# A change to a kernel

A Trainium2 kernel in Tile. Each change is traced through the code before it is run; then its result is given, and at the end why.

## The inputs

From the reference program:

~~~python
D_MODEL = 1024
BATCH = 1
SEQ = 512
DEPTH = 1
GRID_W = 64
PLE_DIM = 256
ATT_HEADS = 8
ATT_KV_HEADS = 2
HEAD_DIM = 128
Q_BLOCK = 128
ROPE_THETA = 10000.0
DN_HEADS = 8
DN_DK = 128
DN_DV = 128
CONV_K = 5
CHUNK = 64
EPS = 1e-6
ATT_W = ATT_HEADS * HEAD_DIM
KV_W = ATT_KV_HEADS * HEAD_DIM
DN_KW = DN_HEADS * DN_DK
DN_VW = DN_HEADS * DN_DV
IN_SIZES = (ATT_W, KV_W, KV_W, ATT_W,
            DN_KW, DN_KW, DN_VW, 2 * DN_HEADS, 2 * DN_HEADS, DN_VW,
            D_MODEL, D_MODEL)
IN_W = ATT_W + 2 * KV_W + ATT_W + 2 * DN_KW + DN_VW + 4 * DN_HEADS + DN_VW + 2 * D_MODEL
CTX_LEN = 256
GLA_HEADS = 4
GLA_DK = 64
GLA_DV = 128
GLA_WIDTH = GLA_HEADS * GLA_DV
GATE_RANK = 16
GATE_NORMALIZER = 16.0
POOL_WINDOWS = (2, 4, 8, 16)
POOL_GROUP = 128
POOL_WIDTH = POOL_GROUP * len(POOL_WINDOWS)
MIX_WIDTH = GLA_WIDTH + POOL_WIDTH
Q_COLS = GLA_HEADS * GLA_DK
K_COLS = GLA_HEADS * GLA_DK
V_COLS = GLA_WIDTH
G_COLS = GLA_WIDTH
A_COLS = 2 * GATE_RANK
OFF_K = Q_COLS
def setup_inputs(seed=0):
    out = dict(first_inputs(seed))
    for name, value in second_inputs(seed + 1).items():
        if name != "x":
            out[name + "_2"] = value
    return out
def setup_inputs(seed=0):
    import zlib
    import numpy as np
    out = dict(_drawn_inputs(seed))
    spreads = {}
    factors = {'q_norm': 7.639,
     'k_norm': 8.0,
     'ple_norm': 3.0,
     'norm1_g_2': 3.633,
     'b_decay_2': 3.991,
     'gla_norm_g_2': 23.201,
     'pool_scale_2': 15.747,
     'dn_norm': 5.037,
     'norm_post': 3.817,
     'norm2_g_2': 8.0}
    for name, (base, spread) in spreads.items():
        noise = np.random.default_rng([zlib.crc32(name.encode()), seed]).standard_normal(out[name].shape)
        drawn = base * np.exp(spread * noise) if base else spread * noise
        out[name] = __import__('jax').numpy.asarray(drawn.astype(out[name].dtype))
    for name, factor in factors.items():
        out[name] = (out[name] * factor).astype(out[name].dtype)
    return out
~~~

## The kernel

This version passes the check below. Parts that the changes do not touch are left out, as marked.

~~~python
import math
from contextlib import ExitStack
import numpy as np
import concourse.bass as bass
import concourse.tile as tile
from concourse import mybir
F32 = mybir.dt.float32
F32R = mybir.dt.float32r
I32 = mybir.dt.int32
AF = mybir.ActivationFunctionType
OP = mybir.AluOpType
AX = mybir.AxisListType
PSUM = bass.MemoryType.PSUM
DRAM = bass.MemoryType.DRAM
S, D, P = 512, 1024, 128
NT, NK = S // P, D // P
EPS = 1e-6
BIG = 1.0e30
def _consts():
    t = np.arange(P)
    f = np.float32
    blocks = {}
# ... lines 23 to 31 left out
    same = (t[:, None] // 64) == (t[None, :] // 64)
# ... lines 33 to 57 left out
        at = 0
# ... lines 59 to 64 left out
CONSTS, COFF = _consts()
class Kernel:
    def __init__(self, tc, A, dbg=None):
        self.tc, self.nc, self.A, self.dbg = tc, tc.nc, A, dbg
        self.uid = 0
    def nm(self, s):
        self.uid += 1
        return f"{s}_{self.uid}"
    def sb(self, pool, shape, tag, dt=F32, bufs=None):
        kw = {} if bufs is None else {"bufs": bufs}
        return pool.tile(shape, dt, tag=tag, name=self.nm(tag), **kw)
    def bank(self, tag="mm"):
        if tag == "mm":
            self.nm_ += 1
            tag = self.mmtags[self.nm_ % len(self.mmtags)]
        return (self.ps if tag in ("mm", "mx", "tp") else self.ps2).tile([P, 512], F32, tag=tag, name=self.nm("ps" + tag), bufs=self.psb[tag])
    def split(self, src, pool, shape, tag, lo_eng=None, scale=None, hi_eng=None, bufs=None):
        nc = self.nc
        hi = self.sb(pool, shape, tag + "h", F32R, bufs)
        lo = self.sb(pool, shape, tag + "l", F32R, bufs)
        nc.scalar.activation(hi, src, AF.Copy)
        self.last_lo = (lo_eng or nc.vector).tensor_tensor(lo, src, hi.bitcast(F32), op=OP.subtract)
        return hi, lo
    def load_w(self, view, c0, n, kt=NK, lo="v"):
        nc = self.nc
        hi = self.wp.tile([P, NK, 256], F32R, tag="wh", name=self.nm("wh"), bufs=self.whb)
        lo_t = self.wp.tile([P, NK, 256], F32R, tag="wl", name=self.nm("wl"), bufs=self.whb)
        for k in range(0, kt, 4):
            ks = slice(k, min(k + 4, kt))
            raw = self.wp.tile([P, 4, 256], F32, tag="wr", name=self.nm("wr"), bufs=self.wrb)
            r = raw[:, :ks.stop - k, :n]
            self.last_w = nc.sync.dma_start(r, view[:, ks, c0:c0 + n])
            nc.scalar.activation(hi[:, ks, :n], r, AF.Copy)
            eng = nc.gpsimd if lo == "m" and (k or self.lo_pool) else nc.vector
            eng.tensor_tensor(lo_t[:, ks, :n], r, hi[:, ks, :n].bitcast(F32), op=OP.subtract)
        if self.side:
            with self.tc.issue_after(self.last_w.ins):
                for _ in range(self.rate):
                    next(self.side, None)
        return hi, lo_t
    def mm3(self, out, terms):
        nc = self.nc
        n = 3 * len(terms)
        i = 0
        for ah, al, bh, bl in terms:
            for x, y in ((ah, bh), (ah, bl), (al, bh)):
                nc.tensor.matmul(out, x, y, start=i == 0, stop=i == n - 1)
                i += 1
    def proj_T(self, w, j, xs, m=128, kt=NK):
        ps = self.bank()
        c = slice(j * P, j * P + m)
        self.mm3(ps[:m, :], [(w[0][:, k, c], w[1][:, k, c], xs[k][0], xs[k][1]) for k in range(kt)])
        return ps
    def proj_tok(self, out, w, xs, t, n=256, kt=NK, ks=None):
        c = slice(t * P, (t + 1) * P)
        self.mm3(out, [(xs[k][0][:, c], xs[k][1][:, c], w[0][:, k, :n], w[1][:, k, :n]) for k in ks or range(kt)])
    def cst(self, name):
        part, o, n = COFF[name]
        return self.ct[part][:, o:o + n]
    def vcol(self, name, k=0, n=1):
        return self.vc[:, self.vcols[name] + k:self.vcols[name] + k + n]
    def bcast_row(self, pool, ap, n, tag):
        t = self.sb(pool, [P, n], tag)
        self.nc.sync.dma_start(t, bass.AP(tensor=ap.tensor, offset=ap.offset, ap=[[0, P], [1, n]]))
        return t
    def tok_stats(self, out, src, scale=1.0):
        junk = self.sb(self.jp, [P, 1024], "junk", mybir.dt.bfloat16)
        w = src.shape[-1]
        self.nc.scalar.activation(junk[:, :w], src, AF.Square, accum_out=out, scale=scale)
    def rpow(self, out, src, mul, p):
        nc = self.nc
        n = src.shape[-1]
        tmp = self.sb(self.jp, [P, 64], "rp", bufs=2)
        nc.vector.tensor_scalar(tmp[:, :n], src, mul, EPS, op0=OP.mult, op1=OP.add)
        self.last_pow = nc.gpsimd.tensor_tensor(out, tmp[:, :n], (self.chalf if p > 0 else self.cmhalf)[:, :n], op=OP.pow)
    def load_cst(self, part):
        n = CONSTS[part].shape[1]
        t = self.sb(self.cp, [P, n] if part == "cst" else [P, CONSTS["cst2"].shape[1]], "cst" if part == "cst" else "csth")
        self.nc.sync.dma_start(t[:, :n], self.A[part])
        self.ct[part] = t
    def setup(self, cp):
        nc, A = self.nc, self.A
        self.xs = []
        def load_x(t):
            xt = self.sb(self.xp, [P, D], "x0", bufs=4)
            nc.sync.dma_start(xt, A["x"][0, t * P:(t + 1) * P, :])
            self.xs.append(xt)
        load_x(0)
        load_x(1)
        self.chalf = cp.tile([P, 64], F32, name="chalf")
        self.cmhalf = cp.tile([P, 64], F32, name="cmhalf")
        nc.gpsimd.memset(self.chalf, 0.5)
        nc.gpsimd.memset(self.cmhalf, -0.5)
        rows = self.sb(self.wp, [P, S], "gth", bufs=2)[:, :P]
        self.vcols = {}
        n = 0
        for name, cnt in (("norm_pre", 8), ("dn_norm", 1), ("norm1_g_2", 8), ("norm2_g_2", 8), ("gla_norm_g_2", 1), ("pool_scale_2", 4)):
            src = A[name]
            (nc.scalar if n < 24 else nc.sync).dma_start(rows[n:n + cnt], src[0].rearrange("(r c) -> r c", c=P))
            self.vcols[name] = n
            n += cnt
        load_x(2)
        load_x(3)
        self.ct = {}
        for part in ("cst", "cst1"):
            self.load_cst(part)
        ps = self.bank("tp")
        nc.tensor.transpose(ps[:, :n], rows[:n, :], self.cst("ident")[:n, :n])
        self.vc = cp.tile([P, P], F32, name="vcols")
        nc.vector.tensor_copy(self.vc[:, :n], ps[:, :n])
        self.dnw = cp.tile([P, 1], F32, name="dnw")
        nc.vector.tensor_scalar(self.dnw, self.vcol("dn_norm"), 0.5, None, op0=OP.mult)
        rows2 = self.sb(self.wp, [P, S], "gth", bufs=2)[:, :P]
        nc.sync.dma_start(rows2[:120], A["conv_w"][0].rearrange("j (r c) -> (j r) c", c=P))
        ps = self.bank("tp")
        nc.tensor.transpose(ps[:, :120], rows2[:120, :], self.cst("ident")[:120, :120])
        self.cw = cp.tile([P, 5, 24], F32, name="cw")
        nc.vector.tensor_scalar(self.cw, ps[:, :120].rearrange("p (j r) -> p j r", j=5), 0.5, None, op0=OP.mult)
    def phase0(self):
        nc, A = self.nc, self.A
        xs = self.xs
        ss = self.sb(self.cp, [P, NT], "ss0")
        r = self.sb(self.cp, [P, NT], "r0")
        for t in range(NT):
            c = slice(t, t + 1)
# ... lines 190 to 193 left out
        for k in range(NK):
            ps = self.bank("tp")
            for t in range(NT):
                nc.tensor.transpose(ps[:, t * P:(t + 1) * P], xs[t][:, k * P:(k + 1) * P], self.cst("ident"))
            w = self.vcol("norm_pre", k)
            hi = self.sb(self.hp, [P, S], f"hTh{k}", F32R)
            lo = self.sb(self.hp, [P, S], f"hTl{k}", F32R)
            nc.scalar.activation(hi, ps, AF.Copy, scale=w)
            nc.vector.scalar_tensor_tensor(lo, ps, w, hi.bitcast(F32), op0=OP.mult, op1=OP.subtract)
            self.hT.append((hi, lo))
    def dn_gates(self):
        nc, A = self.nc, self.A
        cp = self.dc
        w = self.load_w(self.w_in, 5632, 32)
        ps = self.proj_T(w, 0, self.hT, m=32)
        bdT = self.sb(self.wp, [32, S], "gth", bufs=2)
        nc.scalar.activation(bdT, ps[:32], AF.Copy)
        ps = self.bank("tp")
        for t in range(NT):
            nc.tensor.transpose(ps[:, t * 32:t * 32 + 32], bdT[:, t * P:(t + 1) * P], self.cst("ident")[:32, :32])
        bd = self.sb(cp, [P, NT, 2, 16], "bd")
        nc.vector.tensor_copy(bd, ps[:, :128].rearrange("p (t a b) -> p t a b", t=NT, a=2))
        self.beta = self.sb(cp, [P, NT, 16], "beta")
        nc.scalar.activation(self.beta, bd[:, :, 0], AF.Tanh, scale=0.5)
        nc.vector.tensor_scalar(self.beta, self.beta, 0.5, 0.5, op0=OP.mult, op1=OP.add)
        al = self.bcast_row(cp, A["a_log"], 16, "al")
        dtb = self.bcast_row(cp, A["dt_bias"], 16, "dtb")
        ce = self.sb(cp, [P, 64], "ce")
        nc.gpsimd.memset(ce, math.e)
        ea = self.sb(cp, [P, 16], "ea")
        with self.tc.issue_after(self.last_pow.ins):
            nc.gpsimd.tensor_tensor(ea, ce[:, :16], al, op=OP.pow)
        z = self.sb(cp, [P, NT, 16], "z")
# ... lines 227 to 254 left out
        self.grow = self.dp.tile([64, P], F32, name="grow")
        nc.sync.dma_start(self.grow, gT)
    def softplus_tail(self, z, ce):
        nc = self.nc
# ... lines 259 to 286 left out
        th = self.sb(self.qp, [P, S], "cv_t", bufs=2)
        nc.scalar.activation(th, y, AF.Tanh)
        v = lambda x: x.rearrange("p (t e) -> p t e", t=NT)
        nc.vector.scalar_tensor_tensor(out, v(th), 1.0, v(y), op0=OP.add, op1=OP.mult)
    def turn4(self, src):
        ps = self.bank("tp")
        for t in range(NT):
            self.nc.tensor.transpose(ps[:, t * P:(t + 1) * P], src[:, t], self.cst("ident"))
        return ps
    def dn_pair(self, g):
        hd = [self.sb(self.qp, [P, NT, 6, P], "hd", bufs=3) for _ in range(2)]
        vT = [self.sb(self.qp, [P, NT, P], "vT", bufs=2) for _ in range(2)]
        for c0, ch, dst in ((3584, 8, [x[:, :, 0] for x in hd]), (2560, 0, [x[:, :, 1] for x in hd]), (4608, 16, vT)):
            w = self.load_w(self.w_in, c0 + g * 256, 256, lo="m")
            for j in range(2):
                self.conv_silu(self.proj_T(w, j, self.hT), ch + g * 2 + j, dst[j])
        for j in range(2):
            self.dn_head(g * 2 + j, hd[j], vT[j])
# ... lines 305 to 322 left out
        be = self.beta.rearrange("p t (d h) -> p t d h", d=2)[:, :, :, h]
        nc.vector.tensor_tensor(sc, be, rc[:, :, None].to_broadcast([P, NT, 2]), op=OP.mult)
        nc.vector.tensor_scalar(ns, sc, -1.0, None, op0=OP.mult)
        rows = self.sb(self.qp, [P, NT, 2, P], "rows", bufs=1)
        g0 = self.grow
        nc.sync.dma_start(rows, bass.AP(tensor=g0.tensor, offset=g0.offset + h * P, ap=[[0, P], [16 * P, NT], [8 * P, 2], [1, P]]))
# ... lines 329 to 354 left out
    def dn_solve(self, vp):
        nc = self.nc
        M = vp.tile([P, 64, 64], F32, name="slvM")
# ... lines 358 to 376 left out
    def xblk(self, x, d, b):
        return x.rearrange("g (i j) -> i g j", i=64)[:, d * 64 + b * 32:d * 64 + b * 32 + 32]
# ... lines 379 to 431 left out
    def scan_load(self, vp, g):
        nc = self.nc
        G = 2
        hd = {}
        early = self.scn0 if g % 2 == 0 else None
        def tiles(ts):
            for t in ts:
                hd[t] = self.sb(early or vp, [P, G, 6, P], "hdl", bufs=2 if early else 6)
                for i in range(G):
                    nc.sync.dma_start(hd[t][:, i], self.spill[g * G + i][:, t])
        tiles((0, 3))
        T = []
# ... lines 444 to 459 left out
    def sbank(self):
        self.nb += 1
        return self.bank(("dn", "mx", "dn", "ad")[self.nb % 4])
    def scan_step(self, vp, g, step, d):
        nc = self.nc
        G = 2
        hd, T, o, St, wrote = self.scn[g]
        r4 = lambda x: x[:, :G * P].rearrange("p (h e) -> p h e", h=G)
        H = slice(g * G, g * G + G)
# ... lines 469 to 476 left out
        if first:
            R = vt
        else:
# ... lines 480 to 482 left out
            R = self.sb(vp, [P, G, P], "R", bufs=4)
# ... lines 484 to 526 left out
    def scan_norm(self, vp, g):
        nc = self.nc
        G = 2
        o = self.scn.pop(g)[2]
        H = slice(g * G, g * G + G)
# ... lines 532 to 555 left out
        rows = {}
# ... lines 557 to 615 left out
    def att_q(self, g):
        nc = self.nc
        ss = self.sb(self.tp, [P, NT, 2], "ssaq", bufs=2)
        r = self.sb(self.tp, [P, NT, 2], "raq", bufs=2)
        w = self.load_w(self.w_in, g * 256, 256, lo="m")
        q = self.rope_pair(w, "q_norm", ss, lambda: [self.sb(self.ap, [P, 2, 2, P], tag, bufs=n) for tag, n in (("ra", 4), ("rb", 2))])
        fl = lambda x: x.rearrange("p a b -> p (a b)")
        nc.vector.tensor_scalar(r, ss, 1.0, EPS * P, op0=OP.mult, op1=OP.add)
        self.last_pow = nc.gpsimd.tensor_tensor(fl(r), fl(r), self.cmhalf[:, :8], op=OP.pow)
        return q, r
    def att_z(self, g):
        w = self.load_w(self.w_in, 1536 + g * 256, 256, lo="m")
        return [self.gate_silu(self.proj_T(w, j, self.hT), self.sb(self.ap, [P, S], "az", bufs=4)) for j in range(2)]
    def att_core(self, g, qr, us):
        chains = [self.att_head(g * 2 + j, j, qr, us[j]) for j in range(2)]
        while chains:
            chains = [c for c in chains if next(c, 1) is None]
    def att_head(self, h, j, qr, u):
        nc = self.nc
# ... lines 635 to 663 left out
                nc.tensor.transpose(ps[:, t * P:(t + 1) * P], pts[t][:, kc * P:(kc + 1) * P], self.cst("ident"))
            ph, pl = self.split(ps, self.ap, [P, S], "pT", bufs=2)
            vc = slice((kc % 2) * 256 + (h // 4) * P, (kc % 2) * 256 + (h // 4) * P + P)
            vh, vl = self.vs[kc // 2]
            for a, b in ((vh, ph), (vh, pl), (vl, ph)):
                nc.tensor.matmul(o, a[:, vc], b, start=i == 0, stop=i == n - 1)
                i += 1
            yield
        nc.vector.scalar_tensor_tensor(u, o, 0.5, u, op0=OP.mult, op1=OP.mult)
        nc.sync.dma_start(self.ya_d[h], u)
    def gate_silu(self, ps, u=None):
        nc = self.nc
        th = self.sb(self.wp, [P, S], "gth", bufs=2)
        u = self.sb(self.wp, [P, S], "ty", bufs=2) if u is None else u
        nc.scalar.activation(th, ps, AF.Tanh, scale=0.5)
        nc.vector.scalar_tensor_tensor(u, th, 1.0, ps, op0=OP.add, op1=OP.mult)
        return u
    def gate_unit(self, c0, dst, g, silu):
        nc = self.nc
        w = self.load_w(self.w_in, c0 + g * 256, 256, lo="m")
        for j in range(2):
            ps = self.proj_T(w, j, self.hT)
            if silu:
                o = self.gate_silu(ps)
            else:
                o = self.sb(self.wp, [P, S], "gth", bufs=2)
                nc.scalar.activation(o, ps, AF.Tanh, scale=0.5)
            nc.sync.dma_start(dst[g * 2 + j], o)
    def mix_half(self, pool, gate_d, wname, xs, add_d=None, out_d=None):
        nc, A = self.nc, self.A
        out = []
        wv = A[wname][0].rearrange("(k p) c -> p k c", p=P)
        for g in range(4):
            wb = self.load_w(wv, g * 256, 256, lo="m")
            for j in range(2):
                c = g * 2 + j
                th = self.sb(pool, [P, S], "mth", bufs=2)
                nc.sync.dma_start(th, gate_d[c])
                y = self.proj_T(wb, j, xs)
                m = self.sb(self.wp, [P, S], "ty", bufs=2)
                nc.vector.scalar_tensor_tensor(m, th, 1.0, y, op0=OP.add, op1=OP.mult)
                if out_d is not None:
                    nc.sync.dma_start(out_d[c], m)
                else:
                    ad = self.sb(pool, [P, S], "mad", bufs=2)
                    nc.sync.dma_start(ad, add_d[c])
                    nc.gpsimd.tensor_tensor(m, m, ad, op=OP.add)
                    out.append(self.split(m, pool, [P, S], f"mx{c}"))
        return out
    def gemm_tok(self, view, xs, dst, evac, ncol=1024, kt=NK, c0=0):
        for g in range(ncol // 256):
            w = self.load_w(view, c0 + g * 256, 256, kt=kt)
            for tp in range(NT // 2):
                ps = self.bank()
                for i in range(2):
                    self.proj_tok(ps[:, i * 256:(i + 1) * 256], w, xs, tp * 2 + i, kt=kt)
                evac(ps.rearrange("p (t c) -> p t c", t=2), tp, slice(g * 256, g * 256 + 256))
    def resid(self, x, y, wb, out, scale):
        nc = self.nc
        ss = self.sb(self.cp, [P, NT], "rss", bufs=2)
        r = self.sb(self.cp, [P, NT], "rr", bufs=2)
        for t in range(NT):
            c = slice(t, t + 1)
            self.tok_stats(ss[:, c], y[:, t], scale=scale)
            self.rpow(r[:, c], ss[:, c], 1.0 / D, -0.5)
            if scale != 1.0:
                nc.vector.tensor_scalar(r[:, c], r[:, c], scale, None, op0=OP.mult)
            nc.vector.scalar_tensor_tensor(y[:, t], y[:, t], r[:, c], wb, op0=OP.mult, op1=OP.mult)
            nc.vector.tensor_tensor(out[:, t], x[:, t], y[:, t], op=OP.add)
    def turn_split(self, x, pool, tag):
        nc = self.nc
        out = []
        for k in range(NK):
            ps = self.bank("tp")
            for t in range(NT):
                nc.tensor.transpose(ps[:, t * P:(t + 1) * P], x[:, t, k * P:(k + 1) * P], self.cst("ident"))
            out.append(self.split(ps, pool, [P, S], f"{tag}{k}"))
        return out
    def ada(self, pl):
# ... lines 743 to 747 left out
        nc.tensor.transpose(ps[:, :16], cr, self.cst("ident")[:16, :16])
        th = self.sb(pl, [P, 16], "cth")
        sc = self.sb(pl, [P, NK, 2], "csil")
        nc.scalar.activation(th, ps[:, :16], AF.Tanh, scale=0.5)
        nc.vector.scalar_tensor_tensor(th, th, 1.0, ps[:, :16], op0=OP.add, op1=OP.mult)
        nc.vector.tensor_scalar(sc.rearrange("p k a -> p a k"), th.rearrange("p (a k) -> p a k", a=2), 0.5, None, op0=OP.mult)
        w = A["w_ada_2"][0].rearrange("(k p) c -> k p c", p=P)
        mod_d = self.dp.tile([2, 48 * P], F32, name="mod_d")
# ... lines 756 to 771 left out
        rows = self.sb(pl, [64, P], "mrows")
# ... lines 773 to 785 left out
        self.mod_d = mod_d
    def mod_row(self, pool, v, tag):
        return self.bcast_row(pool, self.mod_d[0, v * D:(v + 1) * D], D, tag)
    def norm_mod_T(self, x, nt, which, pool, tag, npool=None):
# ... lines 790 to 805 left out
            y = self.sb(self.wp, [P, S], "ty", bufs=2)
# ... lines 807 to 809 left out
    def gla_decay(self, aT, t, out):
        nc = self.nc
        ps = self.bank("dn")
        nc.tensor.matmul(ps, aT[:, t * P:(t + 1) * P], self.wdec, start=True, stop=True)
        e = self.sb(self.gp, [P, S], "lse", bufs=2)
        nc.scalar.activation(e, ps, AF.Abs)
        nc.scalar.activation(e, e, AF.Exp, scale=-1.0)
        nc.scalar.activation(e, e, AF.Ln, bias=1.0)
        nc.vector.scalar_tensor_tensor(out, ps, 0.0, e, op0=OP.min, op1=OP.subtract)
    def a_low(self, xs, n):
        nc = self.nc
        w = self.load_w(self.w2, 1536, 32)
        ps = self.bank()
        self.mm3(ps[:32, :n], [(w[0][:, k, :32], w[1][:, k, :32], xs[k][0], xs[k][1]) for k in range(NK)])
        aT = self.sb(self.gp, [64, S], "aT", bufs=1)
        nc.gpsimd.memset(aT, 0.0)
        nc.gpsimd.memset(aT[32:33], 1.0)
        nc.scalar.activation(aT[:32, :n], ps[:32, :n], AF.Copy)
        return aT
# ... lines 829 to 874 left out
    def gla_proj(self, hT, g1):
        nc = self.nc
        aT = self.a_low(hT, S)
        self.ls = self.sb(g1, [P, NT, S], "ls")
        for t in range(NT):
            self.gla_decay(aT, t, self.ls[:, t])
        self.gkT, self.gqT = [], []
        for c0, dst, sc, tag in ((256, self.gkT, 1.0, "gk"), (0, self.gqT, 0.125, "gq")):
            w = self.load_w(self.w2, c0, 256, lo="m")
            for j in range(2):
                o = self.sb(g1, [P, S], f"{tag}{j}")
                nc.scalar.activation(o, self.proj_T(w, j, hT), AF.Copy, scale=sc)
                dst.append(o)
        self.gv = self.sb(g1, [P, NT, S], "gv")
        def ev(ps, tp, c):
            nc.scalar.activation(self.gv[:, tp * 2:tp * 2 + 2, c], ps, AF.Copy)
        self.gemm_tok(self.w2, hT, None, ev, ncol=512, c0=512)
        self.gu = []
        for g in range(2):
            w = self.load_w(self.w2, 1024 + g * 256, 256, lo="m")
            for j in range(2):
                o = self.sb(g1, [P, S], f"gu{g}{j}")
                self.gate_silu(self.proj_T(w, j, hT), o)
                self.gu.append(o)
    def gla(self):
# ... lines 900 to 990 left out
        for h in range(4):
            ps = self.turn4(og[:, :, h])
            y = self.sb(self.wp, [P, S], "ty", bufs=2)
            nc.vector.scalar_tensor_tensor(y, ps, gw, self.gu[h], op0=OP.mult, op1=OP.mult)
            out.append(self.split(y, self.up2, [P, S], f"go{h}"))
        return out
    def pool_mix(self, hT):
# ... lines 998 to 1004 left out
        for g2 in range(2):
            w = self.load_w(self.w2, 1568 + g2 * 256, 256, lo="m")
            for j in range(2):
# ... lines 1008 to 1045 left out
                mh, ml = self.split(mf, pp, [P, S], "pmx", bufs=1)
                wr = self.sb(pp, [P, P], "pw", bufs=1)
                nc.sync.dma_start(wr, A["w_pool_2"][0, gi])
                wh, wl = self.split(wr, pp, [P, P], "pws", bufs=2)
                po = self.bank("tp")
                self.mm3(po, [(wh, wl, mh, ml)])
                y = self.sb(self.wp, [P, S], "ty", bufs=2)
                nc.scalar.activation(y, po, AF.Copy, scale=self.vcol("pool_scale_2", gi))
                out.append(self.split(y, self.up, [P, S], f"po{gi}"))
        return out
    def moe_rows(self, hp):
        nc, A = self.nc, self.A
        self.gta = self.mod_row(hp, 2, "gta")
        self.wr = self.sb(hp, [P, NK, 36], "wrt")
        nc.sync.dma_start(self.wr[:, :, :4], A["w_router_group_2"][0].rearrange("(k p) c -> p k c", p=P))
        nc.sync.dma_start(self.wr[:, :, 4:], A["w_router_expert_2"][0].rearrange("(k p) c -> p k c", p=P))
        ps = self.bank("dn")
        for k in range(NK):
            nc.tensor.matmul(ps[:1, :36], self.m2[:, 1, k:k + 1], self.wr[:, k], start=k == 0, stop=k == NK - 1)
        self.wsc = self.wr
        nc.vector.tensor_tensor(self.wsc, self.wr, self.m2[:, 0][:, :, None].to_broadcast([P, NK, 36]), op=OP.mult)
        row = self.sb(hp, [1, 36], "wshr")
        nc.vector.tensor_copy(row, ps[:1, :36])
        ps = self.bank("dn")
        nc.tensor.matmul(ps[:, :36], self.cst("ones")[:1, :], row, start=True, stop=True)
        self.wsh = self.sb(hp, [P, 36], "wsh")
        nc.vector.tensor_copy(self.wsh, ps[:, :36])
        self.x3_d = self.dp.tile([S, D], F32, name="x3_d")
        self.mss = self.sb(self.mp, [P, NT], "mss")
        self.mss4 = self.sb(self.mp, [P, NT, 4], "mss4")
        self.mr = self.sb(self.mp, [P, NT], "mr")
        self.lg = self.sb(self.mp, [P, NT, 36], "lg")
        self.gi = self.sb(self.mp, [P, NT, 32, 5], "gi", F32R)
        nc.vector.tensor_copy(self.gi[:, :, :, 0], self.cst("tok")[:, :, None].to_broadcast([P, NT, 32]))
    def moe_logits(self, x, hp, ts, g, lg):
        nc = self.nc
        n = len(ts)
        pv = self.bank("tp")[:, :n * 256].rearrange("p (t k c) -> p t k c", t=n, k=2)
        for i, t in enumerate(ts):
            for k in range(2):
                nc.tensor.transpose(pv[:, i, k], x[:, t, (g * 2 + k) * P:(g * 2 + k + 1) * P], self.cst("ident"))
        hT = self.sb(hp, [P, 2, 2, P], "h2T", bufs=2)
        nc.scalar.activation(hT[:, :n], pv, AF.Copy)
        for i, t in enumerate(ts):
# ... lines 1090 to 1092 left out
    def moe_norm(self, lg, tp):
        nc = self.nc
        c = slice(tp * 2, tp * 2 + 2)
        nc.vector.tensor_reduce(self.mss[:, c], self.mss4[:, c], axis=AX.X, op=OP.add)
        self.rpow(self.mr[:, c], self.mss[:, c], 1.0 / D, -0.5)
        for i in range(2):
            t = tp * 2 + i
            nc.vector.scalar_tensor_tensor(self.lg[:, t], lg[:, i * 36:(i + 1) * 36], self.mr[:, t:t + 1], self.wsh, op0=OP.mult, op1=OP.add)
        r, rh = self.mr[:, c][:, :, None].to_broadcast([P, 2, 32]), self.gi[:, c, :, 3]
        nc.gpsimd.tensor_copy(rh, r)
        nc.gpsimd.tensor_tensor(self.gi[:, c, :, 4], r, rh.bitcast(F32), op=OP.subtract)
    def first_hot(self, v, mx, n):
        nc, mp = self.nc, self.mp
        eq = self.sb(mp, [P, NT, n], f"fh{n}")
        i = self.cst("iota8")[:, None, :n].to_broadcast([P, NT, n])
        nc.vector.tensor_tensor(eq, v, mx[:, :, None].to_broadcast([P, NT, n]), op=OP.is_equal)
        nc.vector.tensor_tensor(eq, eq, i, op=OP.mult)
        m = self.sb(mp, [P, NT], "fhm")
        nc.vector.tensor_reduce(m, eq, axis=AX.X, op=OP.min)
        oh = self.sb(mp, [P, NT, n], self.nm("oh"))
        nc.vector.tensor_tensor(oh, i, m[:, :, None].to_broadcast([P, NT, n]), op=OP.is_equal)
        return oh
    def moe_route(self):
        nc, mp = self.nc, self.mp
        V = nc.vector
        T3 = lambda n, tag: self.sb(mp, [P, NT, n], tag)
        T2 = lambda tag: self.sb(mp, [P, NT], tag)
        b3 = lambda x, n: x[:, :, None].to_broadcast([P, NT, n])
        v4 = lambda x: x.rearrange("p t (g e) -> p t g e", g=4)
        e4 = lambda x: x[:, :, None, :].to_broadcast([P, NT, 4, 8])
        lg, le = self.lg[:, :, :4], self.lg[:, :, 4:].rearrange("p t (g e) -> p t g e", g=4)
        gm, gp = T2("gm"), T2("gpr")
        V.tensor_reduce(gm, lg, axis=AX.X, op=OP.max)
        ge = T3(4, "ge")
        V.tensor_tensor(ge, lg, b3(gm, 4), op=OP.subtract)
        nc.scalar.activation(ge, ge, AF.Exp)
        ohg = self.first_hot(lg, gm, 4)
        sel = self.sb(mp, [P, NT, 4, 8], "sel")
        g4 = ohg[:, :, :, None].to_broadcast([P, NT, 4, 8])
        V.tensor_tensor(sel, le, g4, op=OP.mult)
        ls = T3(8, "lsel")
        V.tensor_reduce(ls, sel.rearrange("p t g e -> p t e g"), axis=AX.X, op=OP.add)
        m1, m2 = T2("m1x"), T2("m2x")
        V.tensor_reduce(m1, ls, axis=AX.X, op=OP.max)
        oh1 = self.first_hot(ls, m1, 8)
        ls2 = T3(8, "ls2")
        V.scalar_tensor_tensor(ls2, oh1, -3.0e38, ls, op0=OP.mult, op1=OP.add)
        V.tensor_reduce(m2, ls2, axis=AX.X, op=OP.max)
        w1, w2 = T2("w1"), T2("w2")
        V.tensor_tensor(w2, m2, m1, op=OP.subtract)
        nc.scalar.activation(w2, w2, AF.Exp)
        oh2 = self.first_hot(ls2, m2, 8)
        ohs = T3(8, "ohs")
        V.tensor_tensor(ohs, oh1, oh2, op=OP.add)
        mask = T3(32, "mask")
        V.tensor_tensor(v4(mask), g4, e4(ohs), op=OP.mult)
        mf = mask.rearrange("p t e -> p (t e)")
        ps = self.bank("dn")
        nc.tensor.matmul(ps[:, :128], self.cst("s_b"), mf, start=True, stop=False)
        for u in range(1, NT):
            nc.tensor.matmul(ps[:, u * 32:128], self.cst("ones"), mf[:, :128 - u * 32], start=False, stop=u == NT - 1)
        V.tensor_reduce(gp, ge, axis=AX.X, op=OP.add)
        V.reciprocal(gp, gp)
        V.tensor_scalar(w1, w2, 1.0, None, op0=OP.add)
        V.reciprocal(w1, w1)
        V.tensor_tensor(w1, w1, gp, op=OP.mult)
        V.tensor_tensor(w2, w2, w1, op=OP.mult)
        V.tensor_tensor(oh1, oh1, b3(w1, 8), op=OP.mult)
        V.tensor_tensor(oh2, oh2, b3(w2, 8), op=OP.mult)
        V.tensor_tensor(oh1, oh1, oh2, op=OP.add)
        gate = T3(32, "gate")
        V.tensor_tensor(v4(gate), g4, e4(oh1), op=OP.mult)
        V.tensor_copy(self.gi[:, :, :, 1], gate)
        V.tensor_tensor(self.gi[:, :, :, 2], gate, self.gi[:, :, :, 1].bitcast(F32), op=OP.subtract)
        self.rk1 = T3(32, "rk1")
        V.scalar_tensor_tensor(self.rk1, ps[:, :128].rearrange("p (t e) -> p t e", t=NT), 1.0, mask, op0=OP.add, op1=OP.mult)
        self.mask = mask
    def moe_rounds(self):
        nc, mp = self.nc, self.mp
# ... lines 1172 to 1182 left out
    def moe_slots(self, ps, rk, gi, iota):
        nc = self.nc
        hot = self.sb(self.mq, [P, NT, 2, 64], "hot", F32R, bufs=2)
        for i in range(2):
            nc.vector.tensor_tensor(hot[:, :, i], iota[:, None, :].to_broadcast([P, NT, 64]), rk[:, :, i:i + 1].to_broadcast([P, NT, 64]), op=OP.is_equal)
        for t in range(NT):
            nc.tensor.matmul(ps, hot[:, t].rearrange("p i s -> p (i s)"), gi[:, t].rearrange("p e c -> p (e c)"), start=t == 0, stop=t == NT - 1)
    def moe_slot_tiles(self):
        return [self.sb(self.mp, [P, 16], "sl" + a, I32 if a == "i" else F32) for a in "figr"]
# ... lines 1192 to 1204 left out
    def moe_pair(self, wi, wo, tf, ti, g, rt):
        nc, mq = self.nc, self.mq
        X = self.sb(mq, [P, D], "X", bufs=self.xb)
        self.gather = nc.gpsimd.indirect_dma_start(out=X, out_offset=None, in_=self.x3_d, in_offset=bass.IndirectOffsetOnAxis(ap=ti, axis=0))
        nc.vector.tensor_scalar(X, X, rt, None, op0=OP.mult)
        XT = self.sb(mq, [P, NK, P], "XT", bufs=2)
# ... lines 1211 to 1217 left out
        for k in range(NK):
            for i in range(2):
                c = slice(64 * i, 64 * i + 64)
                pe = nc.tensor.matmul(ps[c, :], XT[:, k, c], wi[i](k), start=k == 0, stop=k == NK - 1, tile_position=(0, 64 * i))
        th = self.sb(mq, [P, 256], "mth", bufs=2)
        nc.scalar.activation(th, ps[:, :256], AF.Tanh, scale=0.5)
        nc.vector.scalar_tensor_tensor(th, th, 1.0, ps[:, :256], op0=OP.add, op1=OP.mult)
        self.marks = pe, nc.vector.scalar_tensor_tensor(th, th, 0.5, ps[:, 256:], op0=OP.mult, op1=OP.mult)
        pt = self.bank("tp")
        for k in range(2):
            nc.tensor.transpose(pt[:, k * P:(k + 1) * P], th[:, k * P:(k + 1) * P], self.cst("ident"))
        hT = self.sb(mq, [P, 2, P], "mhT", bufs=1)
        nc.vector.tensor_copy(hT, pt[:, :256].rearrange("p (k c) -> p k c", k=2))
        yh = self.sb(mq, [P, D], "yh", F32R, bufs=self.yb)
        yl = self.sb(mq, [P, D], "yl", F32R, bufs=self.yb)
        for n in range(2):
# ... lines 1234 to 1239 left out
            y = self.sb(mq, [P, 512], "my", bufs=2)
            nc.vector.scalar_tensor_tensor(y, po, g, self.gtm[:, cs], op0=OP.mult, op1=OP.mult)
            nc.scalar.activation(yh[:, cs], y, AF.Copy)
            nc.vector.tensor_tensor(yl[:, cs], y, yh[:, cs].bitcast(F32), op=OP.subtract)
# ... lines 1244 to 1259 left out
    def we_loads(self):
# ... lines 1261 to 1263 left out
        for pr in range(16):
            for q in range(3):
                for i in range(2):
# ... lines 1267 to 1269 left out
                    src = wi_d[pr * 2 + i].rearrange("(k p) c -> p k c", p=P)[:, q * 4:q * 4 + 4] if q < 2 else wo_d[pr * 2 + i].rearrange("(k p) c -> p k c", p=P)
                    self.last_we = nc.sync.dma_start(w, src)
                    yield pr, q, i, w
    def we_next(self):
        with self.tc.issue_after(self.last_w.ins):
            pr, q, i, w = next(self.wegen)
        self.we[pr, q, i] = w
        return pr, q
    def moe(self, x):
        tc, nc, A, mp = self.tc, self.nc, self.A, self.mp
        sl = self.moe_slot_tiles()
        def slots(lo, hi):
            ps = self.bank("dn")
            for pr in range(lo, hi):
                e = slice(pr * 2, pr * 2 + 2)
                self.moe_slots(ps[:, (pr - lo) * 10:(pr - lo) * 10 + 10], self.rk1[:, :, e], self.gi[:, :, e], self.cst("iota64"))
            return self.moe_slot_cols(ps[:, :(hi - lo) * 10].rearrange("p (n c) -> p n c", c=10), sl, lo, hi)
        cols = slots(0, 1)
        ys = []
        for pr in range(16):
            while (pr, 2, 1) not in self.we:
                at = self.we_next()
                if at == (2, 0):
                    tc.add_manual_dep(self.last_we.ins, self.gather.ins.name, mybir.DependencyInfo(mybir.DependencyClass.Sync, mybir.DependencyReason.DATA), reason="after the gather")
                    self.last_w = self.last_we
            we = lambda q, i: self.we[pr, q, i]
            wi = [lambda k, i=i: we(k // 4, i)[:, k % 4] for i in range(2)]
            wo = [lambda k, i=i: we(2, i)[:, k] for i in range(2)]
            ys.append(self.moe_pair(wi, wo, *cols[pr]))
            if pr == 0:
                cols += slots(1, 2)
            if pr < 3:
                with tc.issue_after(self.marks[0].ins), tc.issue_after(self.marks[1].ins):
                    cols += slots(2 << pr, 4 << pr)
                    if pr == 2:
                        self.moe_rounds()
            if len(ys) == 2 or pr >= 14:
                self.moe_add(x, ys)
                ys = []
    def moe_more(self, x, wpool):
        tc, nc, A, mp, mq = self.tc, self.nc, self.A, self.mp, self.mq
        from concourse.bass import ds
        wi_d, wo_d = A["w_expert_in_2"][0], A["w_expert_out_2"][0]
        io = self.sb(mp, [P, 64], "iotar")
        nc.vector.tensor_copy(io, self.cst("iota64"))
        nmore = nc.values_load(self.nmore[0:1, 0:1], min_val=0, max_val=7)
# ... lines 1316 to 1338 left out
    def final(self, x, fp):
# ... lines 1340 to 1342 left out
        nc.sync.dma_start(fg, bass.AP(tensor=row.tensor, offset=row.offset, ap=[[0, P], [1, D]]))
        ss = self.sb(self.mp, [P, NT, 2], "fss")
        r = self.sb(self.mp, [P, NT], "fr")
        for t in range(NT):
            c = slice(t, t + 1)
# ... lines 1348 to 1356 left out
    def build(self, stop=None):
        tc, nc, A = self.tc, self.nc, self.A
        pool = lambda name, side=None, **kw: tc.tile_pool(name=name, bufs=1, reuse_waits="tile", **({"side": side} if side else {}), **kw)
        stk = lambda *a, **kw: (lambda e: (e, e.enter_context(pool(*a, **kw))))(ExitStack())
        wo = lambda n: A[n][0].rearrange("(k p) c -> p k c", p=P)
        with ExitStack() as es:
            self.dp = es.enter_context(tc.tile_pool(name="dp", bufs=1, space=DRAM))
# ... lines 1364 to 1369 left out
            dt = lambda shape, name: self.dp.tile(shape, F32, name=name)
# ... lines 1371 to 1384 left out
            self.ssk = self.dc.tile([P, NT, 8], F32, name="ssk")
            self.ssq = self.dc.tile([P, NT, 8], F32, name="ssq")
            self.sc = self.dc.tile([P, NT, 16], F32, name="sc")
# ... lines 1388 to 1401 left out
            if True:
                with pool("ap") as self.ap:
                    units = [("dz", g) for g in range(4)] + [(f, g) for f in ("ga", "gd") for g in range(4)]
                    def fill(n):
                        for f, g in units[:n]:
                            c0, dst = {"ga": (6688, self.ga_d), "gd": (7712, self.gd_d), "dz": (5664, self.dz_d)}[f]
                            self.gate_unit(c0, dst, g, f == "dz")
                        del units[:n]
# ... lines 1410 to 1412 left out
                    for g in range(4):
# ... lines 1414 to 1428 left out
                        if g == 1:
                            with pool("mrg", side="right") as vp, tc.high_priority(offset=500):
                                self.dn_merge(vp)
                            with tc.issue_after(self.last_pow.ins):
                                self.dn_cols()
                        fill((2, 2, 2, 0)[g])
            es_a.close()
            es_t.close()
            with pool("scn0", side="right") as self.scn0, pool("scn", side="right") as vp:
# ... lines 1438 to 1440 left out
                for n in range(10):
# ... lines 1442 to 1445 left out
                    while chains:
                        chains = [c for c in chains if next(c, 1) is None]
                    for g in range(4):
                        if n == 2 * g + 3 and g < 3:
# ... lines 1450 to 1458 left out
                for h in range(8):
                    y = self.sb(self.wp, [P, S], "ty", bufs=2)
                    nc.sync.dma_start(y, self.ya_d[h])
                    ag.append(self.split(y, rp1, [P, S], f"ag{h}"))
# ... lines 1463 to 1469 left out
            es_x, xp = stk("xr", side="right")
            es_m, mp = stk("mxp", side="right")
            es_g, rp2 = stk("rp2")
            dng = []
            for h in range(6):
                y = self.sb(self.wp, [P, S], "ty", bufs=2)
                nc.sync.dma_start(y, self.yd_d[h])
                dng.append(self.split(y, rp2, [P, S], f"dg{h}"))
            mixT = self.mix_half(mp, self.gd_d, "w_br_dn", dng + self.dlast, add_d=self.ma_d)
            es_g.close()
            es_d.close()
# ... lines 1481 to 1483 left out
            with pool("ep") as ep:
# ... lines 1485 to 1493 left out
                    def ev(ps, tp, c):
                        nc.scalar.activation(y[:, tp * 2:tp * 2 + 2, c], ps, AF.Copy)
                    self.gemm_tok(wo("w_out"), mixT, None, ev)
                    es_m.close()
                    def ev(ps, tp, c):
                        nc.scalar.activation(e[:, tp * 2:tp * 2 + 2, c], ps, AF.Copy)
                    self.gemm_tok(wo("w_ple_proj"), pT, None, ev, kt=2)
                    self.resid(x, y, wb, x, 0.5)
                es_t, x1p = stk("x1p", side="right")
                x1T = self.turn_split(x, x1p, "x1T")
                wb = self.bcast_row(ep, A["ple_norm"], D, "plen")
                def ev(ps, tp, c):
                    th = self.sb(self.wp, [P, S], "gth", bufs=2)
                    v = lambda a: a.rearrange("p (t c) -> p t c", t=2)
                    nc.scalar.activation(v(th), ps, AF.Tanh, scale=0.5)
                    ec = e[:, tp * 2:tp * 2 + 2, c]
                    nc.vector.scalar_tensor_tensor(ec, v(th), 1.0, ec, op0=OP.add, op1=OP.mult)
                self.gemm_tok(wo("w_ple_gate"), x1T, None, ev)
                self.load_cst("cst2")
                with pool("cxp", side="right") as cxp:
                    self.gp = cxp
                    self.ctx_states(cxp)
                es_t.close()
                self.resid(x, e, wb, x, 0.5)
            nc.sync.dma_start(self.x2_d, x)
# ... lines 1519 to 1521 left out
            es_u, self.up = stk("up")
            es_u2, self.up2 = stk("up2")
            es_g1, g1 = stk("g1")
            es_h, h1p = stk("h1")
            with pool("nn", side="right") as nnp:
                h1T = self.norm_mod_T(x, NT, 0, h1p, "h1", nnp)
            es_x.close()
            with pool("ga") as self.gp, pool("pp", side="right") as self.pp:
                po = self.pool_mix(h1T)
                self.gla_proj(h1T, g1)
            es_h.close()
            es_p, self.mp = stk("mp", side="right")
            NW = (3, 6, 5)
            es_wa0, wa0 = stk("weA0", side="right")
            self.wpat = [i for i, n in enumerate(NW) for _ in range(n)]
            self.wepools = [(wa0, NW[0])]
            self.wegen, self.we = self.we_loads(), {}
            for _ in range(NW[0]):
                self.we_next()
            self.itok = self.sb(self.mp, [P, S], "itok")
            nc.sync.dma_start(self.itok, A["itok"])
            self.gtm = self.mod_row(self.mp, 5, "gtm")
            with pool("gp") as self.gp:
                go = self.gla()
            es_g1.close()
            self.go = go + po
            es_x, xp = stk("xr2", side="right")
            if stop == "gla":
                return self.fin(self.dbg, es_u2, es_u, es_x, es_w, es_p2)
            es_wa, wa = stk("weA", side="right")
            self.wepools.append((wa, NW[1]))
            x = self.sb(xp, [P, NT, D], "x")
            with pool("h2p", side="right") as hp:
                self.moe_rows(hp)
                for g in range(4):
                    c = slice(g * 256, g * 256 + 256)
# ... lines 1558 to 1561 left out
                for g in range(4):
                    w = self.load_w(wo("w_out_2"), g * 256, 256, lo="m")
                    for _ in range(2):
                        if len(self.we) < NW[0] + NW[1]:
                            self.we_next()
                    c = slice(g * 256, g * 256 + 256)
                    for tp in range(2):
                        ps = self.bank()
                        for i in range(2):
                            self.proj_tok(ps[:, i * 256:(i + 1) * 256], w, self.go, tp * 2 + i, ks=(4, 5, 6, 7, 0, 1, 2, 3))
                        y = self.sb(self.wp, [P, S], "ty", bufs=2)
                        v, ps = (a.rearrange("p (t c) -> p t c", t=2) for a in (y, ps))
                        for i in (slice(0, 1), slice(1, 2)) if (g, tp) == (3, 1) else (slice(0, 2),):
                            n = i.stop - i.start
                            ts = slice(tp * 2 + i.start, tp * 2 + i.stop)
                            nc.vector.tensor_tensor(v[:, i], ps[:, i], self.gta[:, None, c].to_broadcast([P, n, 256]), op=OP.mult)
                            nc.vector.tensor_tensor(x[:, ts, c], x[:, ts, c], v[:, i], op=OP.add)
                            self.moe_logits(x, hp, range(ts.start, ts.stop), g, lg[tp])
                            for t in range(ts.start, ts.stop):
                                self.tok_stats(self.mss4[:, t, g:g + 1], x[:, t, c])
                        nc.sync.dma_start(self.x3_d[tp * 256:tp * 256 + 256, c].rearrange("(t p) c -> p t c", p=P), x[:, tp * 2:tp * 2 + 2, c])
                        if g == 3:
                            self.moe_norm(lg[tp], tp)
                self.moe_route()
            es_u2.close()
            es_u.close()
            es_u0.close()
            es_w.close()
            self.x = x
            if stop == "h2":
                return self.fin(self.dbg, es_wa, es_p, es_x, es_p2)
            self.xb, self.yb = 2, 3
            with pool("weB") as wb, pool("mq") as self.mq:
                self.wepools.append((wb, NW[2]))
                self.moe(x)
                self.web = NW[1]
                self.final(x, self.mq)
                self.moe_more(x, wa)
            for e_ in (es_wa, es_x, es_wa0, es_p, es_p2):
                e_.close()
    def fin(self, dbg, *stacks):
        dbg(self)
        for e in stacks:
            e.close()
_INS = [
# ... lines 1607 to 1611 left out
def kernel(**inputs):
# ... lines 1613 to 1616 left out
    for name, a in [(n, inputs[n]) for n in _INS] + list(CONSTS.items()):
        a = np.ascontiguousarray(a)
        arrays[f"in_{name}_dram"] = a
        aps[name] = nc.dram_tensor(f"in_{name}_dram", a.shape, mybir.dt.from_np(a.dtype), kind="ExternalInput").ap()
    aps["out"] = nc.dram_tensor("out_0_dram", (1, S, D), F32, kind="ExternalOutput").ap()
# ... lines 1622 to 1626 left out
~~~

## The check

Each version is built for the chip and then run in the instruction-level simulator with its race detector on. The run must end, and the outputs must be finite and agree with the reference within bounds. A version can fail by a data race, a semaphore race, a deadlock, NaN or inf, wrong values, a read of memory that it has not written, or a refusal by the build. The simulator fills memory that was never written with NaN and refuses most reads of bytes that still belong to an earlier tile. Tile gives a tile its slot at its first write; tiles of one tag take their slots in the order in which the code first writes them, while other ready work may be reordered; a deadlock over slots is found when the kernel is built.

## Change 1, to the kernel above

~~~diff
--- before.py
+++ after.py
@@ -155,7 +155,7 @@
         self.cmhalf = cp.tile([P, 64], F32, name="cmhalf")
         nc.gpsimd.memset(self.chalf, 0.5)
         nc.gpsimd.memset(self.cmhalf, -0.5)
-        rows = self.sb(self.wp, [P, S], "gth", bufs=2)[:, :P]
+        rows = self.sb(self.wp, [P, S], "ty", bufs=2)[:, :P]
         self.vcols = {}
         n = 0
         for name, cnt in (("norm_pre", 8), ("dn_norm", 1), ("norm1_g_2", 8), ("norm2_g_2", 8), ("gla_norm_g_2", 1), ("pool_scale_2", 4)):
@@ -174,7 +174,7 @@
         nc.vector.tensor_copy(self.vc[:, :n], ps[:, :n])
         self.dnw = cp.tile([P, 1], F32, name="dnw")
         nc.vector.tensor_scalar(self.dnw, self.vcol("dn_norm"), 0.5, None, op0=OP.mult)
-        rows2 = self.sb(self.wp, [P, S], "gth", bufs=2)[:, :P]
+        rows2 = self.sb(self.wp, [P, S], "ty", bufs=2)[:, :P]
         nc.sync.dma_start(rows2[:120], A["conv_w"][0].rearrange("j (r c) -> (j r) c", c=P))
         ps = self.bank("tp")
         nc.tensor.transpose(ps[:, :120], rows2[:120, :], self.cst("ident")[:120, :120])
@@ -206,7 +206,7 @@
         cp = self.dc
         w = self.load_w(self.w_in, 5632, 32)
         ps = self.proj_T(w, 0, self.hT, m=32)
-        bdT = self.sb(self.wp, [32, S], "gth", bufs=2)
+        bdT = self.sb(self.wp, [32, S], "ty", bufs=2)
         nc.scalar.activation(bdT, ps[:32], AF.Copy)
         ps = self.bank("tp")
         for t in range(NT):
@@ -673,8 +673,8 @@
         nc.sync.dma_start(self.ya_d[h], u)
     def gate_silu(self, ps, u=None):
         nc = self.nc
-        th = self.sb(self.wp, [P, S], "gth", bufs=2)
-        u = self.sb(self.wp, [P, S], "ty", bufs=2) if u is None else u
+        th = self.sb(self.wp, [P, S], "ty", bufs=2)
+        u = th if u is None else u
         nc.scalar.activation(th, ps, AF.Tanh, scale=0.5)
         nc.vector.scalar_tensor_tensor(u, th, 1.0, ps, op0=OP.add, op1=OP.mult)
         return u
@@ -686,7 +686,7 @@
             if silu:
                 o = self.gate_silu(ps)
             else:
-                o = self.sb(self.wp, [P, S], "gth", bufs=2)
+                o = self.sb(self.wp, [P, S], "ty", bufs=2)
                 nc.scalar.activation(o, ps, AF.Tanh, scale=0.5)
             nc.sync.dma_start(dst[g * 2 + j], o)
     def mix_half(self, pool, gate_d, wname, xs, add_d=None, out_d=None):
@@ -1055,7 +1055,6 @@
         return out
     def moe_rows(self, hp):
         nc, A = self.nc, self.A
-        self.gta = self.mod_row(hp, 2, "gta")
         self.wr = self.sb(hp, [P, NK, 36], "wrt")
         nc.sync.dma_start(self.wr[:, :, :4], A["w_router_group_2"][0].rearrange("(k p) c -> p k c", p=P))
         nc.sync.dma_start(self.wr[:, :, 4:], A["w_router_expert_2"][0].rearrange("(k p) c -> p k c", p=P))
@@ -1503,7 +1502,7 @@
                 x1T = self.turn_split(x, x1p, "x1T")
                 wb = self.bcast_row(ep, A["ple_norm"], D, "plen")
                 def ev(ps, tp, c):
-                    th = self.sb(self.wp, [P, S], "gth", bufs=2)
+                    th = self.sb(self.wp, [P, S], "ty", bufs=2)
                     v = lambda a: a.rearrange("p (t c) -> p t c", t=2)
                     nc.scalar.activation(v(th), ps, AF.Tanh, scale=0.5)
                     ec = e[:, tp * 2:tp * 2 + 2, c]
@@ -1531,7 +1530,7 @@
                 self.gla_proj(h1T, g1)
             es_h.close()
             es_p, self.mp = stk("mp", side="right")
-            NW = (3, 6, 5)
+            NW = (3, 7, 4)
             es_wa0, wa0 = stk("weA0", side="right")
             self.wpat = [i for i, n in enumerate(NW) for _ in range(n)]
             self.wepools = [(wa0, NW[0])]
@@ -1540,7 +1539,7 @@
                 self.we_next()
             self.itok = self.sb(self.mp, [P, S], "itok")
             nc.sync.dma_start(self.itok, A["itok"])
-            self.gtm = self.mod_row(self.mp, 5, "gtm")
+            self.gta = self.mod_row(self.mp, 2, "gate")
             with pool("gp") as self.gp:
                 go = self.gla()
             es_g1.close()
@@ -1582,6 +1581,7 @@
                         nc.sync.dma_start(self.x3_d[tp * 256:tp * 256 + 256, c].rearrange("(t p) c -> p t c", p=P), x[:, tp * 2:tp * 2 + 2, c])
                         if g == 3:
                             self.moe_norm(lg[tp], tp)
+                self.gtm = self.mod_row(self.mp, 5, "gate")
                 self.moe_route()
             es_u2.close()
             es_u.close()
~~~

### Trace

1. The diff, in order.
- `setup`: `rows` and `rows2` move from wp tag "gth" to "ty" (`bufs=2`, [P,512] F32, 2 KiB a slot).
- `dn_gates`: `bdT` moves the same way.
- `gate_silu`: `th` becomes a "ty" tile, and with `u is None` the result `u` is `th` itself.
- `gate_unit`: the non-silu `o` becomes "ty".
- `moe_rows`: the `self.gta` row leaves pool hp.
- PLE gate `ev`: `th` becomes "ty".
- `NW` goes from (3,6,5) to (3,7,4).
- Before `gla`: `self.gtm` is replaced by `self.gta = self.mod_row(self.mp, 2, "gate")`.
- After the last residual loop and before `moe_route`: `self.gtm = self.mod_row(self.mp, 5, "gate")`.

2. `setup` and `dn_gates`. `rows` is filled by six DMAs, rows 0 to 29 (8+1+8+8+1+4 = 30), then read by `nc.tensor.transpose(ps[:, :n], rows[:n, :], ...)` with n=30. `rows2` takes the second slot and 120 rows, all of them written before `rows2[:120, :]` is read. `bdT` [32,512] is the third "ty" tile and takes the slot of `rows`, whose last reader is that transpose. The transpose needs only its DMAs and the constants, so nothing there waits on `bdT`. Bytes outside the written rows are not read. Closed.

3. `gate_silu` in place. Does the merged tile lose a value? The lines are `nc.scalar.activation(th, ps, AF.Tanh, scale=0.5)` and `nc.vector.scalar_tensor_tensor(u, th, 1.0, ps, op0=OP.add, op1=OP.mult)`. With `u = th`, output and first input are the same access pattern, offset zero. The Trainium skill warns of operands that overlap partially, where a two-port mode splits the pattern. Here the overlap is exact, so each element is read before its own position is written. One input is PSUM `ps`, which rules the two-port mode out as well. The ACT write followed by the Vector read is a tracked cross-engine dependency. The value stays (tanh+1)*ps. Only one operand comes from PSUM, so the instruction is legal.

4. `gate_silu` with `u` given. In `att_z`, `u` is an "az" tile in ap; in `gla_proj`, `o` is a g1 tile. `th` is then a "ty" tile that is free after the Vector read. Neither printed caller holds another "ty" tile at the call.

5. Slot deadlock on "ty". The two tags gave four slots; now there are two. A hang needs a "ty" tile that stays live across two further "ty" allocations on which its own release depends.
- `gate_unit`: the first trip takes slot 0, j=1 takes slot 1, and the next unit takes slot 0 after the DMA into `dst[g*2]`. That DMA needs only `o`.
- `mix_half`: `m` is released by a DMA or by `split`; its gate value `th` is a "mth" tile in another pool.
- PLE `ev`: `th` dies at `nc.vector.scalar_tensor_tensor(ec, v(th), 1.0, ec, ...)`. There are 8 trips (4 g by 2 tp), each releasing one slot.
- The loads from `ya_d` and `yd_d`, and the `y` of `gla` and `pool_mix`, each die at the following `split`.

The hunks that now allocate "ty" are `setup`, `dn_gates`, `gate_silu`, `gate_unit` and `ev`, and in none of their printed callers is an older "ty" tile held for later use. `scan_norm` and `norm_mod_T` are partly left out and are not guessed at; no printed call from them reaches the changed functions. Less overlap costs time only.

6. First-write order on the merged tag. Could the write of an older tile sit behind one of a younger tile on another queue? In the attention loop the printed "ty" writes are ACT Tanh instructions in code order. `dn_merge` runs under `tc.high_priority(offset=500)`, but its body is left out; the printed lines show no "ty" there. Nothing found.

7. The "gate" tag in mp. The pool has `bufs=1`, so `gta` and `gtm` share one 4 KiB slot. `gta` is written by the broadcast DMA from `mod_d[0, 2*D:3*D]`, before `gla`. `ada` makes `mod_d` (`self.mod_d = mod_d`), and `gtm` was already read from it at this same place. Its printed readers are `nc.vector.tensor_tensor(v[:, i], ps[:, i], self.gta[:, None, c]...)`, from (g,tp)=(0,0) to the two halves at (3,1). All precede the new `gtm` line in code. The first write of `gtm` therefore waits for the last Vector read of `gta`.

8. Does that wait close a cycle on the sync queue? In the code the `gtm` DMA stands behind the last `x3_d` store, which itself waits for the add after that same multiply. The multiply needs `ps`, whose weights were loaded earlier on the queue. Nothing before the wait depends on `gtm`. Its first printed reader is `nc.vector.scalar_tensor_tensor(y, po, g, self.gtm[:, cs], ...)` in `moe_pair`, reached after `moe_route`. `gla`, between the old and new places, is partly left out; no printed line of it names `gtm`. Does a stale read of row 2 remain possible? `self.gtm` is a new tile with its own dependencies, so `moe_pair` waits for row 5.

9. `NW`. `wpat` becomes three 0s, seven 1s and four 2s: 14 entries still. Prefetch: 3 before `gla`, so len is 3. In the g loop the guard is `len(self.we) < 10`, with 2 tries for each of 4 g, so 8 tries for 7 loads. By g: 5, 7, 9, then 10 with one try refused. Load 9 uses pool index 1, already appended. Load 10 is the first with pool index 2, and it is asked for inside `moe`, after `self.wepools.append((wb, NW[2]))`. No index out of range.

10. Reuse distance. If a pool's loads rotate through its count, load i reuses the slot of i-14: 14 after 0, 17 after 3 (pool 1: 3..9 then 17..23), 24 after 10. That equals the old distance. Pair 2 needs loads 12 to 17; 14 to 17 wait for loads 0 to 3, all of pair 0, whose `moe_pair` is already issued. The `at == (2, 0)` branch meets loads 12 and 13, as before, and orders them after the gather of pair 1, which does not need them. No cycle. `we_loads` itself is partly left out.

11. `self.web = NW[1]` is now 7. `moe_more` is partly left out; the number still matches the count for pool `wa`.

12. Space. A weight tile is four row blocks of the input matrix, or two of the output one; `wi[i](k)` gives a 512-column PSUM result, so 4*512*4 = 8192 bytes. While h2p is open: weA +8192, wp -4096 (two "gth" slots), hp -4096 (`gta`), mp unchanged at 4096 for one row. The net is 0 bytes. After `es_w.close()`, weA is +8192 and weB -8192, again 0, with wp gone in both versions. Earlier phases only shrink. An unseen remaining "gth" user would spoil the sum, but left-out parts are said to be untouched and no printed line keeps the tag.

13. Weighing. The riskiest new access is the `gtm` DMA into the slot of `gta`. It is closed by code order: every printed `self.gta` read lies in the loop above it, and `self.gtm` is first read in `moe_pair`. Next is the halved "ty" rotation, closed in step 5, and then the exact space balance. No fault is found in the printed lines; the forecast is a pass, with space and unseen "ty" holders as the residual risk.

Verdict before the run: it passes the check (chance of passing: 82 in 100).

### Result

The version deadlocked.

~~~text
DeadlockException: Deadlock detected!
Tile gate_2101_10976 (needed by I-10977, InstTensorTensor from kernel.py::1163) is waiting for a slot of tag 'gate' of pool 'mp' (bufs=1); all of that tag's slots are held by gate_2075_10915.
If the tiles on a line above must be live at the same time, raise bufs= for their tag or give some of them another tag.
  line 1622, in kernel: with tile.TileContext(nc, schedule_with_timeline_sim=True) as tc:
~~~

## Trying a fix

Step 7 counted two users of tag "gate" in pool mp and missed a third: `gate = T3(32, "gate")` in `moe_route`, where `T3` allocates from `self.mp`. The message says that its tile, gate_2101, needed by the tensor_tensor at line 1163, finds the one slot held by gate_2075. Counting `nm` calls back from gate_2101 (ps 2100, mask 2099, down to gm 2076) makes gate_2075 the `gtm` row. That row is released only after `moe_pair`, whose route columns need `gate`: a cycle. The change's `self.gtm = self.mod_row(self.mp, 5, "gate")` sets it off. A repair can keep one shared row slot under a tag `moe_route` does not use. "gtm", the row's own tag before the change, is proven free in mp; more buffers would cost 4 KiB each.

~~~diff
--- before.py
+++ after.py
@@ -1540,5 +1540,5 @@
             self.itok = self.sb(self.mp, [P, S], "itok")
             nc.sync.dma_start(self.itok, A["itok"])
-            self.gta = self.mod_row(self.mp, 2, "gate")
+            self.gta = self.mod_row(self.mp, 2, "gtm")
             with pool("gp") as self.gp:
                 go = self.gla()
@@ -1582,5 +1582,5 @@
                         if g == 3:
                             self.moe_norm(lg[tp], tp)
-                self.gtm = self.mod_row(self.mp, 5, "gate")
+                self.gtm = self.mod_row(self.mp, 5, "gtm")
                 self.moe_route()
             es_u2.close()
~~~

The two rows share one slot whose first tile dies in the residual loop, and `moe_route` gets its own 512-byte "gate" slot back. Pool mp then holds 4096 plus 512 bytes for them, exactly as before the change, so the balance of weA against wp and hp stays at zero. The scheduler had already passed the merged "ty" tag as far as line 1163. The residual risk is the expert loads under the new `NW`, and left-out lines. Chance of passing: 88 in 100.

The patched version passed the check.

The run confirms that the two rows can share the slot of tag "gtm" once `moe_route` has "gate" to itself, and that the new `NW` and the merged "ty" tag pass with it; the patched version was not run on a chip. For the check the patch cures the fault and adds no order beyond the shared slot that the change wanted. It gives up no part of the change. No printed line shows another place to mend.

## Why change 1 failed

Tiles of one tag in one pool share its `bufs` slots, whichever helper makes them. With `bufs=1`, a tile must not be needed for the last read of the tile that holds the slot. The rule is in the message, and the tag string alone decides who shares.

Before the change `gtm` had its own tag and `gta` lay in hp, so in the printed code the routing tile was alone on tag "gate" in `mp`.

On a chip. The build stops while the instructions are being ordered, so no program exists and nothing reaches a chip.

The trace in hindsight. Step 7 went wrong: "so `gta` and `gtm` share one 4 KiB slot". It assumed that these two were the only users of the tag and did not look for "gate" among the tags of `mp`.

Step 8 looked for a cycle only on the sync queue: "Nothing before the wait depends on `gtm`". It passed over `moe_route`, which allocates between the write of `gtm` and its read in `moe_pair`. Following `gate` into `self.gi`, then `slots`, `cols` and `moe_pair` would have closed the loop.

Step 12's "mp unchanged" is also off: the routing tile of 4*32*4 = 512 bytes joined the shared slot, so mp shrank by 512 bytes in the failing version. The patched version gives them back. Step 13's "No fault is found" falls with step 7.

To carry over. When a change gives a long-lived tile a new tag in a `bufs=1` pool, list every tile of that pool with the same tag string, those made through helpers such as `T3` included. Then check that no later one must be written before the holder's last read. With more buffers the same check applies as soon as every slot of the tag is held.
